# A change to a kernel

A Trainium2 kernel in raw Bass. Each change is traced through the code before it is run; then its result is given, and at the end why.

## The inputs

From the reference program:

~~~python
D_MODEL = 2048
BATCH = 1
SEQ = 256
DEPTH = 2
N_A_LAYERS = DEPTH // 2
N_B_LAYERS = DEPTH - N_A_LAYERS
SSM_WIDTH = D_MODEL // 2
SSM_GROUP = 16
SSM_GROUPS = SSM_WIDTH // SSM_GROUP
SSM_STATE = 64
DT_MIN = 0.001
DT_MAX = 0.1
N_HEADS = 16
HEAD_DIM = 128
N_KV_HEADS = 4
HEADS_PER_KV = N_HEADS // N_KV_HEADS
ATTN_WIDTH = N_HEADS * HEAD_DIM
KV_WIDTH = N_KV_HEADS * HEAD_DIM
N_BRANCH = 3
CMP_BLOCK = 32
CMP_STRIDE = 16
SEL_BLOCK = 64
N_SELECT = 16
WINDOW = 512
Q_BLOCK = 64
B_IN_WIDTH = ATTN_WIDTH * (1 + N_BRANCH) + N_BRANCH * N_HEADS
LN_EPS = 1e-5
DEEPNORM_ALPHA = (2 * DEPTH) ** 0.25
DEEPNORM_BETA = (8 * DEPTH) ** -0.25
MASK_VALUE = -1e30
FORCE_SCORE = 1e6
DEPTH_2 = 1
EPS = 1e-6
CHUNK = 64
A_HEADS = 8
A_DK = 128
A_DV = 128
A_WIDTH = A_HEADS * A_DV
B_QK_HEADS = 4
B_V_HEADS = 8
B_DK = 128
B_DV = 128
B_WIDTH = B_V_HEADS * B_DV
CONV = 4
B_CONV_CH = 2 * B_QK_HEADS * B_DK + B_WIDTH
MIX_WIDTH = A_WIDTH + B_WIDTH
P_HEADS = 8
N_KEYS = 128
P_DKEY = 256
def setup_inputs(seed=0):
    out = dict(first_inputs(seed))
    for name, value in second_inputs(seed + 1).items():
        if name != "x":
            out[name + "_2"] = value
    return out
def setup_inputs(seed=0):
    import zlib
    import numpy as np
    out = dict(_drawn_inputs(seed))
    spreads = {}
    factors = {'a_lam_re': 64.0,
     'a_lam_im': 29.016,
     'a_log_dt': 31.488,
     'a_b_re': 34.808,
     'a_b_im': 36.864,
     'a_c_re': 34.184,
     'a_c_im': 34.304,
     'a_b_glu': 61.037,
     'cmp_pos_k': 64.0,
     'cmp_pos_v': 8.0,
     'hgrn_norm_g_2': 57.886,
     'gdn_norm_g_2': 58.392,
     'final_norm_g_2': 24.596,
     'ffn_norm_g_2': 19.873}
    for name, (base, spread) in spreads.items():
        noise = np.random.default_rng([zlib.crc32(name.encode()), seed]).standard_normal(out[name].shape)
        drawn = base * np.exp(spread * noise) if base else spread * noise
        out[name] = jnp.asarray(drawn.astype(out[name].dtype))
    for name, factor in factors.items():
        out[name] = (out[name] * factor).astype(out[name].dtype)
    return out
~~~

## The kernel

This version passes the check below. Parts that the changes do not touch are left out, as marked.

~~~python
import itertools
from collections import namedtuple
from contextlib import ExitStack
import numpy as np
import concourse.bass as bass
from concourse import mybir
F32 = mybir.dt.float32
F32R = mybir.dt.float32r
BF16 = mybir.dt.bfloat16
U32 = mybir.dt.uint32
ALU = mybir.AluOpType
ACT = mybir.ActivationFunctionType
AX = mybir.AxisListType
P = 128
T = 256
TT = T // P
D = 2048
KC = D // P
PIECES = 4
PIECE = 1024
RAW = 3
SLOTS = 6
BANKS = 3
BANK = 512
# ... lines 25 to 29 left out
NCMP, CSTRIDE, CBLOCK = (T - 32) // 16 + 1, 16, 32
# ... lines 31 to 40 left out
N_A_IN, N_GLU, N_A_OUT, N_KV, N_B_IN, N_B_OUT, N_IN2, N_OUT2, N_WQ = 8, 2, 4, 12, 32, 8, 28, 8, 8
AT_A_IN = 0
AT_GLU = AT_A_IN + N_A_IN
# ... lines 44 to 54 left out
SEGMENTS = (((AT_B_IN + 8, "weights", 0),)
            + tuple((AT_B_IN + 9 + n, "weights", 8 * (n % 3) + n // 3 - n) for n in range(24))
            + ((AT_IN2, "weights", 0),)
# ... lines 58 to 63 stand in the diff
LOW0 = RING0 + RAW * PIECE
WORK0 = LOW0 + SLOTS * PIECE // 2
X_HIGH = SLOTS * PIECE
SMALL_HIGH = X_HIGH + KC * T
ROUNDED = SMALL_HIGH + 1024
KINDS = [[(i, half, kk) for i in order for half in range(2) for kk in range(KC // PIECES)]
# ... lines 70 to 72 left out
def channel_products(w, x, ws, xs):
    (wh, wl), (xh, xl) = w, x
    return ((wh[:, ws], xh[:, xs]), (wl[:, ws], tops(xh, xs.start, xs.stop)),
            (tops(wh, ws.start, ws.stop), xl[:, xs]))
def token_products(w, x, ws, xs):
# ... lines 78 to 87 stand in the diff
    def __init__(self, eng, own):
        self.eng, self.own, self.n = eng, own, {}
    def __call__(self, ins, sem=None):
        sem = self.own if sem is None else sem
# ... lines 92 to 95 left out
class Kernel:
    def __init__(self, nc, ctx, ins, out):
        self.nc, self.ctx, self.ins, self.out, self.part = nc, ctx, ins, out, []
        self.mem = ctx.enter_context(nc.sbuf_tensor("mem", [P, MEM], F32))
        self.rounded = ctx.enter_context(nc.sbuf_tensor("rounded", [P, ROUNDED], F32R))
        self.ps = ctx.enter_context(nc.psum_tensor("ps", [P, 8, BANK], F32))
        self.landed = [self.sem(f"piece_landed_{s}") for s in range(RAW)]
        self.high_done = self.sem("high_done")
        self.low_done = self.sem("low_done")
        self.multiplied = self.sem("multiplied")
        self.bank_free = self.sem("bank_free")
        self.cleared = self.sem("semaphores_cleared")
        (self.rows_done, self.rows_drained, self.first_in, self.normed, self.turned, self.flattened, self.x_high,
         self.x_low) = (self.sem("next_" + n) for n in
                        "rows_done rows_drained first_pieces normed turned flattened x_high x_low".split())
        self.kept = []
        self.issued = 0
# ... lines 113 to 116 left out
        self.spare = self.at(2 * P - WORK0, 8)
        self.part = []
    def sem(self, name):
        handle = self.nc.alloc_semaphore(name)
        self.part.append(handle)
        return handle
    def owned(self):
        own, self.part = self.part, []
# ... lines 125 to 129 left out
    def clear(self, pool, sems, past):
        pool.wait_ge(self.multiplied, past)
        for s in sems:
            pool.sem_clear(s)
        self.nc.gpsimd.memset(self.spare[:, 7:8], 0.0).then_inc(self.cleared, 1)
    def at(self, off, n):
        assert WORK0 + off + n <= MEM, (off, n)
        return self.mem[:, WORK0 + off:WORK0 + off + n]
    def split_x(self, low, at=0, n=KC * T):
        return self.rounded[:, X_HIGH + at:X_HIGH + at + n], self.at(low, n // 2).bitcast(BF16)
    def split_small(self, low, n, at=0):
        return self.rounded[:, SMALL_HIGH + at:SMALL_HIGH + at + n], self.at(low, n // 2).bitcast(BF16)
    def raw(self, s):
        return self.mem[:, RING0 + s * PIECE:RING0 + (s + 1) * PIECE]
    def parts(self, s):
        low = LOW0 + s * PIECE // 2
        return self.rounded[:, s * PIECE:(s + 1) * PIECE], self.mem[:, low:low + PIECE // 2].bitcast(BF16)
# ... lines 147 to 152 left out
    def stream(self, sp, upto, ahead=RAW):
        upto = min(PIECES * upto + ahead, PIECES * AT_EXPERTS + RAW)
        while self.issued < upto:
            i = self.issued
# ... lines 157 to 159 left out
            src = self.ins[name]
            groups = (end - i) // RAW
            if i >= RAW and groups >= 2:
                with sp.Fori(0, groups) as g:
                    for j in range(RAW):
                        sp.wait_ge(self.low_done, g * RAW + (i + j - RAW + 1))
                        sp.dma_start(self.raw(ring(i + j) % RAW),
                                     src[bass.ds(g * RAW + (i + j + shift), 1)].rearrange("a p n -> (a p) n")
                                     ).then_inc(self.landed[ring(i + j) % RAW], 16)
                self.issued += groups * RAW
            else:
                if i >= RAW:
                    sp.wait_ge(self.low_done, i - RAW + 1)
                sp.dma_start(self.raw(ring(i) % RAW), src[i + shift]).then_inc(self.landed[ring(i) % RAW], 16)
                self.issued += 1
# ... lines 175 to 181 stand in the diff
        r = ring(c)
        wh, wl = self.parts(r % SLOTS)
        dve.wait_ge(self.high_done, m * per + (c + 1))
        self.nc.vector.tensor_tensor(wl, self.raw(r % RAW), wh.bitcast(F32),
                                     ALU.subtract).then_inc(self.low_done, with_skipped(c))
# ... lines 187 to 196 left out
    def piece_products(self, c, part, bank, act, kind):
        products = channel_products if kind == "channel" else token_products
        for n, (i, half, kk) in enumerate(KINDS[part % 2]):
            kc = part * (KC // PIECES) + kk
            if kind == "channel":
                ws = slice(kk * 256 + half * P, kk * 256 + half * P + P)
# ... lines 203 to 211 left out
    def piece(self, pe, c, act, kind):
        t, part = divmod(c, PIECES)
        if part == 0:
            pe.wait_ge(self.bank_free, t + 1)
        pe.wait_ge(self.low_done, c + 1)
        self.piece_products(c, part, t % BANKS, act, kind).then_inc(self.multiplied, 1)
    def multiply(self, pe, first, n, act, kind, ready=None):
        def body(t, j, g):
            bank = (first + j) % BANKS
            pe.wait_ge(self.bank_free, g * BANKS + (first + j + 1))
            for part in range(PIECES):
                c = PIECES * (first + j) + part
                if ready is not None:
                    pe.wait_ge(ready, part + 1)
                pe.wait_ge(self.low_done, g * PIECES * BANKS + (c + 1))
                self.piece_products(c, part, bank, act, kind).then_inc(self.multiplied, 1)
        self.tiles(pe, n, body)
    def row_products(self, c, part, bank, act, tt):
        order = [(i, kk) for i, half, kk in KINDS[part % 2] if half == tt]
        for n, (i, kk) in enumerate(order):
            kc = part * (KC // PIECES) + kk
# ... lines 233 to 237 left out
    def split_and_drain(self, eng, first, n, split, emit=None):
        def pieces(c, g):
            for part in range(PIECES):
                split(eng, PIECES * (first + c) + part, g, PIECES * BANKS)
        def drain(t, j, g):
            if emit:
                eng.wait_ge(self.multiplied, g * PIECES * BANKS + PIECES * (first + j + 1))
# ... lines 245 to 278 left out
class FirstTile:
    def __init__(self, k, index, x, flat, pieces, banks):
        self.k, self.index, self.tile = k, index, FIRST_TILES[index]
        self.x, self.flat, self.pieces, self.banks = x, flat, pieces, banks
    def fetch(self, sp):
        k = self.k
        name, shift = next((name, PIECES * shift) for end, name, shift in SEGMENTS if self.tile < end)
        for part in range(PIECES):
            sp.dma_start(self.pieces[:, part * PIECE:(part + 1) * PIECE],
                         k.ins[name][k.issued + shift]).then_inc(k.first_in, 16)
# ... lines 289 to 299 left out
    def products(self, pe, tt, part):
# ... lines 301 to 305 left out
        for kk, half in itertools.product(range(KC // PIECES), range(2)):
            w_at, x_at = part * PIECE + kk * 256 + half * P, (part * (KC // PIECES) + kk) * T + tt * P
            to = half * 256 + tt * P
            mm = k.nc.tensor.matmul(k.ps[:, self.tile % BANKS, to:to + P], self.pieces[:, w_at:w_at + P],
                                    self.flat[:, x_at:x_at + P], start=(tt == 0 and part == 0 and kk == 0 and half == 0),
                                    stop=(tt == 1 and part == PIECES - 1 and kk == KC // PIECES - 1 and half == 1),
                                    skip_group_check=True)
# ... lines 313 to 319 left out
    def high(self, act, part):
        k, cols = self.k, slice(part * 1024, part * 1024 + 1024)
        act.wait_ge(k.flattened, 8 * self.index + 4 + part + 1)
        k.nc.scalar.copy(self.x[0][:, cols], self.flat[:, cols]).then_inc(k.x_high, 1)
    def low(self, dve, part):
        k, cols = self.k, slice(part * 1024, part * 1024 + 1024)
        dve.wait_ge(k.x_high, PIECES * self.index + part + 1)
        k.nc.vector.tensor_tensor(self.x[1][:, cols], self.flat[:, cols], self.x[0][:, cols].bitcast(F32),
                                  ALU.subtract).then_inc(k.x_low, 1)
    def x_ready(self, pe, part):
        pe.wait_ge(self.k.x_low, PIECES * self.index + part + 1)
class Residual:
# ... lines 332 to 336 left out
    def pieces(self, j):
        at = PIECES * (self.first + j)
# ... lines 339 to 341 left out
    def fetch(self, sp, upto):
        for i, (to, name, layer) in enumerate(self.loads):
            self.k.stream(sp, self.first + 2 + 2 * i, ahead=0)
            src = self.k.ins[name]
            sp.dma_start(to, src if layer is None else src[layer]).then_inc(self.rows_in, 16)
        self.k.stream(sp, upto, ahead=0)
# ... lines 348 to 350 left out
    def multiply(self, pe):
        k, t = self.k, self.first + self.n - 1
        k.multiply(pe, self.first + 1, self.n - 2, self.act, "token")
        for tt in range(TT):
            pe.wait_ge(k.bank_free, t + 1 + 2 * tt)
            for part in range(PIECES):
                c = PIECES * t + part
                if tt == 0:
                    pe.wait_ge(k.low_done, c + 1)
                mm = k.row_products(c, part, self.row_bank(tt), self.act, tt)
                if tt:
                    mm.then_inc(k.multiplied, 1)
            if tt == 0:
                mm.then_inc(k.rows_done, 1)
    def row_bank(self, tt):
        return (self.first + self.n - 1 + 2 * tt) % BANKS
    def last_rows(self, dve, v, tt):
        k, n = self.k, self.n
        t = self.first + n - 1
        at = tt * D + (n - 1) * 256
        if tt == 0:
            dve.wait_ge(k.rows_done, self.index)
        else:
            dve.wait_ge(k.multiplied, PIECES * (t + 1))
# ... lines 375 to 387 left out
        at = tt * D + j * 256
# ... lines 389 to 405 left out
    def high(self, act):
        k, n = self.k, self.n
        a = k.stepper(act, k.astep)
        def squares(j):
            act.wait_ge(k.bank_free, self.drained(j))
            for tt in range(TT):
                self.square(a, tt, j)
        for j in range(n):
            for c in self.pieces(j):
                k.high(act, c)
            if self.scale == 1.0 and j >= 2:
                squares(j - 2)
        if self.scale == 1.0:
            squares(n - 2)
        k.nc.scalar.activation(k.spare[:, 4:6], k.spare[:, 0:2], ACT.Sqrt)
    def low(self, dve):
        k, n = self.k, self.n
        v = k.stepper(dve, k.vstep)
        def rows(a, j):
            return a.rearrange("p (a n) -> p a n", a=TT)[:, :, j * 256:(j + 1) * 256]
        for j in range(n):
            for c in self.pieces(j):
                k.low(dve, c)
            if j:
                t = self.first + j - 1
                dve.wait_ge(k.multiplied, PIECES * (t + 1))
                k.nc.vector.scalar_tensor_tensor(
                    out=rows(self.dst, j - 1), in0=rows(self.x, j - 1), scalar=self.scale,
                    in1=k.ps[:, t % BANKS, :].rearrange("p (a n) -> p a n", a=TT), op0=ALU.mult,
                    op1=ALU.add).then_inc(k.bank_free, 1)
                if self.scale != 1.0:
                    dve.wait_ge(k.bank_free, self.drained(j - 1))
                    for tt in range(TT):
                        at = 6 * n * tt + 6 * (j - 1)
                        own = tt * D + (j - 1) * 256
                        v(k.nc.vector.bn_stats(self.stats[:, at:at + 6], self.dst[:, own:own + 256]))
MAGIC = float(3 << 22)
TWO_PI = (6.28125, 0.00193500518798828125, 3.0199159819e-07)
STEP = 4
NG = T // STEP
S5_TMP, S5_M0, S5_UZ, S5_COS, S5_SIN, S5_PAR = 0, 2048, 4096, 8192, 10240, 12288
# ... lines 447 to 450 left out
def s5_mixer(k):
    nc, ps, ins = k.nc, k.ps, k.ins
    uz = k.at(S5_UZ, 4096)
    x_raw = k.at(S5_BT, 4096)
# ... lines 455 to 462 left out
    b2 = k.at(S5_B2, 2048)
    magz = b2
    bt = [k.at(S5_BT + 2048 * l, 2048) for l in range(STEP)]
    ct = [k.at(S5_CT + 2048 * d, 2048) for d in range(STEP + 1)]
    cos3, sin3 = (k.at(o, 2048).rearrange("p (i t) -> p i t", t=NG) for o in (S5_COS, S5_SIN))
# ... lines 468 to 475 left out
    gel_parts, yy_parts = k.split_x(S5_GLOW, 0, 2048), k.split_x(S5_YLOW, 2048, 2048)
    rows, dst = k.at(8192, 4096), k.at(12288, 4096)
    xs, z_done, g_high, g_low, sig_done, y_done, y_high, y_low = (k.sem(n) for n in (
        "x_rows z_silu g_high g_low sigmoids y_gated y_high y_low").split())
    rows_in, stats = k.sem("ln_rows"), k.at(LN_ST, 48)
    G0, A0, N_GA = PIECES * AT_GLU, PIECES * AT_A_OUT, PIECES * (N_GLU + N_A_OUT)
# ... lines 482 to 488 stand in the diff
        return a[64 * f:64 * f + 64, 1024 * part:1024 * part + 1024].rearrange("p (i c) -> p i c", c=32)[
            :, :, 16 * f:16 * f + 16]
    def dense_of(a, part, f):
        return a[64 * f:64 * f + 64, 512 * part:512 * part + 512].rearrange("p (i c) -> p i c", c=16)
    SPREADS = (bb, b2, b2, b2, ct[1], ct[2], ct[3], ct[4])
    powers, turned, b_copied, c_powers = (k.sem(n) for n in "b_powers b_turned b_copied c_powers".split())
# ... lines 495 to 499 left out
    s_sum, s_read, m_sum, decay, decay_wide, m_copied, m_ready, h_ready, y_sum, gelu_done = (k.sem("s5_" + n) for n in (
        "group_sums sums_read kernels_sum decay decay_wide kernels_copied kernels_ready states_ready y_sum gelu").split())
    S_BANK, Y_BANK = (4, 0), (4, 6)
    y_at = lambda j: ps[:, Y_BANK[j // 4] + (j % 4) // 2, (j % 2) * T:(j % 2) * T + T]
    def high(act, n):
        act.wait_ge(x_in[n], 16)
        nc.scalar.copy(xh[:, n * 1024:(n + 1) * 1024], x_raw[:, n * 1024:(n + 1) * 1024]).then_inc(x_high, 1)
    def sync(sp):
# ... lines 508 to 516 stand in the diff
        k.stream(sp, AT_KV, ahead=0)
    def scalar(act):
# ... lines 519 to 541 stand in the diff
                    ins = nc.scalar.copy(dense_of(out, part, f), own(src, part, f))
            ins.then_inc(sem, 1)
        def expand(n):
# ... lines 545 to 547 left out
            if n in (2, 3):
                act.wait_ge(turned, 4 * n)
            for part in range(2):
# ... lines 551 to 558 stand in the diff
                act.wait_ge(turned, 4 * l + n + 1)
                nc.scalar.copy(bt[l][:, n * BANK:(n + 1) * BANK], ps[:, 4 + n, :]).then_inc(b_copied, 1)
        def beside(t):
            if t == 2:
                expand(0)
            if t >= 4:
                turned_out(t - 4)
            if t >= 5:
# ... lines 567 to 573 stand in the diff
            act.wait_ge(k.multiplied, PIECES * (t + 1))
            dst, src = uz[:, t * BANK:(t + 1) * BANK], ps[:, t % BANKS, :]
            if t < N_A_IN // 2:
                dst = dst.rearrange("p (b l n) -> p b l n", b=2, l=STEP)
                src = src.rearrange("p (b n l) -> p b l n", b=2, l=STEP)
            nc.scalar.copy(dst, src).then_inc(k.bank_free, 1)
            if t == 1:
                make_dense(c_dense, ct[0], c_in_dense)
            if t == 2:
                expand(1)
        zero = k.spare[:, 0:1]
# ... lines 585 to 595 left out
        for h in range(2):
            for s in range(4):
                rows = slice(32 * s, 32 * s + 32)
                dst = mats[h].rearrange("p (n c) -> p n c", c=P)[rows, :, 32 * s:32 * s + 32]
                src = ps[rows, 2 + h, :].rearrange("p (n c) -> p n c", c=32)
                nc.scalar.copy(dst, src).then_inc(m_copied, 1)
        act.wait_ge(skip_in, 16)
# ... lines 603 to 612 left out
        for h in range(2):
            act.wait_ge(y_sum, 2 * h + 2)
            for n in range(2):
                j = 4 * h + 2 * n
                dst = gel[:, j * T:(j + 2) * T].rearrange("p (b n l) -> p b l n", b=2, l=STEP)
                src = ps[:, Y_BANK[h] + n, :].rearrange("p (b l n) -> p b l n", b=2, l=STEP)
                nc.scalar.activation(dst, src, ACT.Gelu_apprx_tanh).then_inc(gelu_done, 1)
# ... lines 620 to 623 left out
        for n in range(N_GLU):
            more(4 if n == 0 else 2)
            t = AT_GLU + n
            act.wait_ge(k.multiplied, PIECES * (t + 1))
# ... lines 628 to 634 left out
            nc.scalar.copy(half(yy_parts[0], n), half(yy, n)).then_inc(y_high, 1)
# ... lines 636 to 638 left out
    def tensor(pe):
        def turn(l):
            src = (bb, b2)[min(l, 1)]
            if l == 0:
                pe.wait_ge(consts, 16)
# ... lines 644 to 682 left out
        def outputs(h, sp):
# ... lines 684 to 686 left out
            for jj in range(4):
                j = 4 * h + jj
                for l in range(STEP):
                    for c in range(2):
                        for s in (2 * sp, 2 * sp + 1):
                            i = 4 * j + s
                            at = c * BANK + ((s % 2) * 4 + jj) * NG
                            mm = nc.tensor.matmul(y_at(j)[32 * s:32 * s + 32, l * NG:(l + 1) * NG],
                                                  ct[l + 1][:, c * 1024 + i * 32:c * 1024 + i * 32 + 32],
                                                  hs[u][:, at:at + NG], start=False,
                                                  stop=(j % 2 == 1 and l == STEP - 1 and c == 1),
                                                  skip_group_check=True)
            mm.then_inc(y_sum, 1)
        def gated_pieces(first, n, parts, low, glu):
            for t in range(first, first + n):
                pe.wait_ge(k.bank_free, t + 1)
                for part in range(PIECES):
                    piece = PIECES * t + part
                    pe.wait_ge(k.low_done, piece + 1)
                    pe.wait_ge(low, 1 + part // 2)
                    for i, kk, sub in itertools.product(range(3), range(ECH // PIECES), range(4 if glu else 2)):
                        c = part * (ECH // PIECES) + kk
                        if glu:
                            out = ps[:, t % BANKS + 3 * (sub // 2), (sub % 2) * T:(sub % 2) * T + T]
                            a, b = channel_products(k.parts(piece % SLOTS), parts,
                                                    slice(kk * 512 + sub * P, kk * 512 + sub * P + P),
                                                    slice(c * T, (c + 1) * T))[i]
                        else:
                            out = ps[:, t % BANKS + 3 * sub, :]
                            a, b = token_products(k.parts(piece % SLOTS), parts, slice(kk * 512, (kk + 1) * 512),
                                                  slice(c * T + sub * P, c * T + sub * P + P))[i]
                        mm = nc.tensor.matmul(out, a, b, start=(c == 0 and i == 0 and (not glu or sub % 2 == 0)),
# ... lines 719 to 725 stand in the diff
        pe.wait_ge(b_copied, 4 * STEP)
        sums(0)
        pe.wait_ge(k.bank_free, AT_A_IN + 6 + BANKS)
        kernels()
        pe.wait_ge(k.bank_free, AT_A_IN + N_A_IN + BANKS)
# ... lines 731 to 739 left out
        gated_pieces(AT_A_OUT, N_A_OUT - 1, yy_parts, y_low, False)
        t = AT_A_OUT + N_A_OUT - 1
        pe.wait_ge(k.bank_free, t + 1)
        for sub in range(TT):
            for part in range(PIECES):
                piece = PIECES * t + part
                if sub == 0:
                    pe.wait_ge(k.low_done, piece + 1)
                for i, kk in itertools.product(range(3), range(ECH // PIECES)):
                    c = part * (ECH // PIECES) + kk
                    a, b = token_products(k.parts(piece % SLOTS), yy_parts, slice(kk * 512, (kk + 1) * 512),
                                          slice(c * T + sub * P, c * T + sub * P + P))[i]
                    mm = nc.tensor.matmul(ps[:, t % BANKS + 3 * sub, :], a, b, start=(c == 0 and i == 0),
                                          stop=(c == ECH - 1 and i == 2))
                if sub:
                    mm.then_inc(k.multiplied, 1)
            if sub == 0:
                mm.then_inc(k.rows_done, 1)
    def gpsimd(pool):
        for a in (bb, ct[1], ct[2], ct[3], ct[4]):
            nc.gpsimd.memset(a, 0.0).then_inc(cleared, 1)
    def vector(dve):
        v = k.stepper(dve, k.vstep)
# ... lines 763 to 770 stand in the diff
        def x_low_of(n):
# ... lines 772 to 779 stand in the diff
        v(ts_(q["n"], q["x"], 1.0 / (2 * np.pi), MAGIC, ALU.mult, ALU.add))
        v(ts_(q["n"], q["n"], -MAGIC, None, ALU.add))
        v(stt(out=q["r"], in0=q["n"], scalar=-TWO_PI[0], in1=q["x"], op0=ALU.mult, op1=ALU.add))
        for part in TWO_PI[1:]:
            v(stt(out=q["r"], in0=q["n"], scalar=-part, in1=q["r"], op0=ALU.mult, op1=ALU.add))
        v(ts_(q["r"], q["r"], 3.1415925, -3.1415925, ALU.min, ALU.max))
        v(ts_(q["half"], q["r"], 0.5, None, ALU.mult), angle)
        v(tt(q["inv"], q["lr"], q["lr"], ALU.mult))
# ... lines 788 to 796 stand in the diff
        v(tt(q["ar"], q["mag"], q["c"], ALU.mult))
        v(tt(q["ai"], q["mag"], q["s"], ALU.mult))
# ... lines 799 to 812 left out
        def turn_by(n, src, re, im, conjugate=False, lows=0):
# ... lines 814 to 816 left out
            (o_r, o_i), (s_r, s_i) = ((r3(a[:, 0:512]), r3(a[:, 512:])) for a in (out, src))
# ... lines 818 to 917 left out
        for h, part in itertools.product(range(2), range(2)):
# ... lines 919 to 972 left out
ATT_SRC, GATE_LOW, ATT_OUT, OUTS = ATT + 1024, ATT + 4992, ATT + 3776, 7
# ... lines 974 to 983 left out
        mm = k.nc.tensor.matmul(out[:, tt * width:tt * width + n], x[:, c * T + tt * P:c * T + tt * P + P],
                                w[:, c * n:(c + 1) * n], start=(c == 0), stop=(c == KC - 1))
    return mm
FLAT1, FIRST1, FLAT2, FIRST2, FLAT3, FIRST3 = 6144, 33152, 4096, 14336, 28160, 14336
def attention(k, before):
    nc, ps = k.nc, k.ps
    hT = k.split_x(H1_LOW)
# ... lines 991 to 1001 left out
    src = [k.at(ATT_SRC + CBLOCK * n_cmp * i, CBLOCK * n_cmp) for i in range(2)]
# ... lines 1003 to 1017 left out
     o_read, z_ready, y_ready, full, split) = (k.sem("att_" + n) for n in (
         "masks cmp_scores cmp_raised cmp_exp cmp_norm scores_ready max_ready probs_ready turned cmp_turned "
         "turned_copied cmp_copied out_ready out_read z_ready y_ready y_turned y_high").split())
# ... lines 1021 to 1032 left out
        at = (tile + g // 2) * BANK + kb * 256 + (g % 2) * HD
        return kv[:, at:at + HD]
    low = k.sem("att_y_low")
# ... lines 1036 to 1051 left out
        at = [PIECES]
# ... lines 1053 to 1107 left out
        for part in range(PIECES - 1):
# ... lines 1109 to 1114 left out
        for part in range(PIECES):
# ... lines 1116 to 1180 left out
        at = [PIECES]
# ... lines 1182 to 1206 left out
        def copy(i):
            tt, h = STEPS[i]
            act.wait_ge(turned, i + 1)
            if i >= 2:
                act.wait_ge(o_ready, i - 1)
            n = 2 * (tt + 1) * P
            nc.scalar.copy(probT[i % 2][:, 0:n], ps[:, 5, 0:n]).then_inc(pt_ready, 1)
# ... lines 1214 to 1237 left out
        for part in range(PIECES):
# ... lines 1239 to 1289 left out
        at = [PIECES]
# ... lines 1291 to 1332 left out
        def copy(i):
            tt, h = STEPS[i]
            s = st[i % 2]
            if i >= 2:
                dve.wait_ge(o_read, i - 1)
            dve.wait_ge(e_ready, i + 1)
            v(nc.vector.reciprocal(s[:, 6:8], s[:, 4:6]))
            v(tt_(s[:, 8:10], s[:, 6:8], gate[:, tt * 48 + 16 + h:tt * 48 + 48:16], ALU.mult))
            dve.wait_ge(c_turned, i + 1)
            v(nc.vector.tensor_copy(cT[i % 2][0:NCMP, :], ps[0:NCMP, 6 + i % 2, 384:512]), ct_ready)
# ... lines 1343 to 1362 left out
        for part in range(PIECES):
# ... lines 1364 to 1418 left out
PRB, QKV, TOK = 14336, 18432, 22528
CM, UM, TM, QM = 14336, 6144, 18432, 20480
NM, AM, QKT = 26624, 28672, 30720
MASKS, GDN_SMALL, BA, W_BETA, BETA_LOW = 32768, 34176, 34752, 34784, 35040
HG_LG, HG_TRI, GAINS, NORM_ST, HG_FAC, SQ = 35168, 35232, 35264, 35520, 35680, 35744
XN_LOW = 36896
# ... lines 1425 to 1434 left out
def second_mixers(k, before):
    nc, ps = k.nc, k.ps
    xT = k.split_x(XN_LOW)
# ... lines 1438 to 1446 left out
    src, qkv, tok, cw = k.at(PRB, 4096), k.at(QKV, 4096), k.at(TOK, 4096), k.at(GDN_SMALL, 64)
# ... lines 1448 to 1460 left out
    half = lambda a, f: a[:, f * 1024:(f + 1) * 1024]
# ... lines 1462 to 1494 left out
    squared, mean, root, gated, full, split = (k.sem("gn_" + n) for n in
# ... lines 1496 to 1500 left out
    low = k.sem("mix_low")
# ... lines 1502 to 1516 left out
    def tensor(pe):
        at = [PIECES]
# ... lines 1519 to 1552 left out
        for part in range(PIECES):
# ... lines 1554 to 1558 left out
        for part in range(PIECES):
# ... lines 1560 to 1701 left out
        def turn_mix(i):
# ... lines 1703 to 1707 left out
            for c in range(2):
                for tt in range(TT):
                    kc = 2 * b + c
# ... lines 1711 to 1728 left out
        at = [PIECES]
# ... lines 1730 to 1779 left out
        for part in range(PIECES):
# ... lines 1781 to 1913 left out
        part = k.at(W_BETA, T)
# ... lines 1915 to 1925 left out
    def vector(dve):
        v = k.stepper(dve, k.vstep)
        tt_, ts_, stt = nc.vector.tensor_tensor, nc.vector.tensor_scalar, nc.vector.scalar_tensor_tensor
        at = [PIECES]
# ... lines 1930 to 1979 left out
        for part in range(PIECES):
# ... lines 1981 to 2172 left out
        def gate(i, tt, at=0, n=1024):
# ... lines 2174 to 2216 left out
        def mix_low(i):
            b = MIX_TURN[i]
            dve.wait_ge(split, i + 1)
            tt_(ml[:, b * BANK:(b + 1) * BANK], ps[:, MIX_BANKS[i], :],
                mh[:, b * BANK:(b + 1) * BANK].bitcast(F32), ALU.subtract).then_inc(low, 1)
# ... lines 2222 to 2234 left out
WG, HN_LOW, YACC = 0, 32768, H3
# ... lines 2236 to 2255 left out
def peer(k, before):
    nc, ps = k.nc, k.ps
    hT = k.split_x(HN_LOW)
    h3, hn, f_st = k.at(H3, 4096), k.at(0, 4096), k.at(FFN_ST, 64)
    k.h3_rows = nc.dram_tensor("h3_rows", (P, TT * D), F32, kind="Internal").ap()
    k.spilled, f_mean, f_root = (k.sem("fn_" + n) for n in "rows_spilled means roots".split())
    tile = FirstTile(k, 2, hT, k.at(FLAT3, 4096), k.at(FIRST3, 4096), (4, 5, 6, 7))
    final, f_rows = k.at(10240, 4096), k.at(8192, 2048)
    fin_in, fin_squared, fin_mean, fin_root, fin_recip, fin_scaled, out_first, out_second, out_stored = (
        k.sem("fin_" + n) for n in "rows squares means roots reciprocals scaled first second stored".split())
    fin = k.at(6144, 64)
    packed, pack_done = k.at(WG, 2048).bitcast(BF16), k.sem("ex_packed")
    v_tops = [k.at(WG + 2048 + PIECE // 2 * part, PIECE // 2).bitcast(BF16) for part in range(SLOTS)]
# ... lines 2269 to 2271 left out
    at = lambda i, n=512: k.at(TOPS + 512 * i, n)
# ... lines 2273 to 2283 left out
    gparts = [k.split_small(P + 256 * i - WORK0, 512, 512 * i) for i in range(2)]
# ... lines 2285 to 2287 left out
    rows_ready, last_row, cols_ready, product, placed, merged = (k.sem("gm_" + n) for n in (
        "rows_ready last_row_ready cols_ready product placed merged").split())
    stored, gelu_done, gated, g_high, g_low, y_full, y_free, reloaded = (k.sem("ex_" + n) for n in (
        "stored gelu_done gated g_high g_low y_full y_free rows_reloaded").split())
    E0 = PIECES * AT_EXPERTS
    WITH_UP = PAIRS - LEAD
    BODY, UNROLLED = 6, 2
    rounds = WITH_UP // BODY
    PER = 2 * PIECES * BODY
# ... lines 2297 to 2325 left out
    def sync(sp):
        def load(c, tile, part, m=0, looped=False):
            sp.wait_ge(k.low_done, m * PER + (c - RAW + 1))
            at_ = PIECES * tile + part
            src = (k.ins["experts"][bass.ds(m * PER + at_, 1)].rearrange("a p n -> (a p) n") if looped
                   else k.ins["experts"][at_])
            sp.dma_start(k.raw(c % RAW), src).then_inc(k.landed[c % RAW], 16)
        def step(j, m, looped):
            if j == WITH_UP + 4:
                sp.dma_start(f_rows, k.ins["final_norm_g_2"]).then_inc(fin_in, 16)
            if j < WITH_UP:
                for part in range(PIECES):
# ... lines 2338 to 2345 left out
        k.stream(sp, AT_EXPERTS, ahead=0)
# ... lines 2347 to 2356 left out
    def tensor(pe):
# ... lines 2358 to 2366 left out
            mm.then_inc(sums, 1)
        def up_piece(c, part, bank, m=0, looped=False):
            pe.wait_ge(k.low_done, m * PER + (c + 1))
            for n, (i, half, kk) in enumerate(KINDS[part % 2]):
                kc = part * (KC // PIECES) + kk
                a, b = channel_products(k.parts(c % SLOTS), hT,
                                        slice(kk * 256 + half * P, kk * 256 + half * P + P),
                                        slice(kc * T, (kc + 1) * T))[i]
                if looped and i == 1:
                    b = packed[:, kc * T:(kc + 1) * T]
                mm = nc.tensor.matmul(ps[:, bank, half * T:half * T + T], a, b,
                                      start=(part == 0 and n == 0),
                                      stop=(part == PIECES - 1 and n == len(KINDS[0]) - 1), skip_group_check=True)
            mm.then_inc(k.multiplied, 1)
# ... lines 2381 to 2405 left out
        def gates(n):
# ... lines 2407 to 2417 left out
            mm.then_inc(product, 1)
        def down(j, m, looped):
# ... lines 2420 to 2423 left out
            for part in range(PIECES):
                c = v_piece(j, part)
                pe.wait_ge(k.low_done, m * PER + (c + 1))
                for tt in range(TT):
# ... lines 2428 to 2430 left out
                                   LAST_WAIT[2 * part + tt])
                    elif j < WITH_UP and (looped or n >= 4):
                        pe.wait_ge(y_free, m * 8 * BODY + (n - 3))
                    bank = 4 + n % 4 if j < WITH_UP else LAST_BANK[2 * part + tt]
                    for i, half in itertools.product((0, 1, 2) if tt == 0 else (2, 1, 0), range(2)):
                        a, b = token_products(k.parts(c % SLOTS), gparts[j % 2],
                                              slice(half * BANK, (half + 1) * BANK),
                                              slice(half * T + tt * P, half * T + tt * P + P))[i]
                        if i == 2 and dense(j, m):
                            b = v_tops[c % SLOTS][:, half * BANK:(half + 1) * BANK]
                        mm = nc.tensor.matmul(ps[:, bank, :], a, b,
                                              start=(j <= WITH_UP and half == 0 and i == 2 * tt),
                                              stop=((j < WITH_UP or j == PAIRS - 1) and half == 1 and
                                                    i == 2 - 2 * tt),
                                              skip_group_check=True)
                    mm.then_inc(k.multiplied if tt else y_full, 1)
# ... lines 2447 to 2454 left out
        for part in range(PIECES - 1):
# ... lines 2456 to 2459 left out
        for part in range(PIECES):
# ... lines 2461 to 2476 left out
        piece = 0
# ... lines 2478 to 2483 left out
    def scalar(act):
        a = k.stepper(act, k.astep)
        early = iter(range(E0, E0 + PIECES * (LEAD + 1)))
        def high(n):
            for _, c in zip(range(n), early):
                k.high(act, c)
        def copy(h):
            act.wait_ge(sums, h + 1)
            nc.scalar.copy(sc.rearrange("p (t n) -> p t n", t=TT)[:, :, h * 256:(h + 1) * 256],
                           ps[:, 3 + h % 5, :].rearrange("p (t n) -> p t n", t=TT)).then_inc(copied, 1)
        def gelu(c, bank, m=0):
            act.wait_ge(k.multiplied, m * PER + (c + 1))
# ... lines 2496 to 2498 left out
        def row(n):
# ... lines 2500 to 2502 left out
            if n >= 3:
                act.wait_ge(product, n - 2)
# ... lines 2505 to 2510 left out
                           ps[:, GATE_BANK[n % 3], :].rearrange("p (j i) -> p j i", i=P)[:, :, 2 * STORED:]
                           ).then_inc(placed, 1)
        def top(j, part, m):
            c = v_piece(j, part)
            act.wait_ge(g_low, BODY * (UNROLLED - 1) + 4)
            act.wait_ge(k.landed[c % RAW], (m * (PER // RAW) + (ring(c) // RAW + 1)) * 16)
            act.wait_ge(k.multiplied, m * PER + (c - SLOTS + 1))
            nc.scalar.copy(v_tops[c % SLOTS], k.raw(c % RAW))
        def step(j, m, looped):
            if looped or 1 <= j <= WITH_UP:
                gelu(u_piece(j + LEAD - 1, PIECES - 1), (j + LEAD - 1) % 3, m)
            act.wait_ge(gated, m * BODY + (j + 1))
            if looped or j >= 2:
                act.wait_ge(k.multiplied, m * PER + (v_piece(j - 2, PIECES - 1) + 1))
            nc.scalar.copy(gparts[j % 2][0], w[:, bass.ds(m * (512 * BODY) + j * 512, 512)]).then_inc(g_high, 1)
            if j < WITH_UP:
                for part in range(PIECES):
                    if dense(j, m):
                        top(j, part, m)
                    k.high(act, v_piece(j, part), m, PER)
            if j < PAIRS - 1:
                for part in range(PIECES):
                    if j >= WITH_UP:
                        top(j + 1, part, m)
                    k.high(act, v_piece(j, PIECES) + part, m, PER)
            if j == BODY - 1 and not looped:
                act.wait_ge(g_low, 4)
                for part in range(PIECES):
                    cols = slice(part * PIECE, (part + 1) * PIECE)
                    nc.scalar.copy(packed[:, cols], tops(hT[0], cols.start, cols.stop)).then_inc(pack_done, 1)
        for tt in range(TT):
            before.last_squares.last_squares(act, a, tt)
# ... lines 2543 to 2549 left out
        for part in range(PIECES):
# ... lines 2551 to 2553 left out
        for h in range(PH):
# ... lines 2555 to 2561 left out
            act.wait_ge(k.multiplied, PIECES * (AT_WQ + h + 1))
            nc.scalar.copy(qry[:, h * BANK:(h + 1) * BANK], ps[:, (AT_WQ + h) % BANKS, :]).then_inc(k.bank_free, 1)
            if h:
                copy(h - 1)
        for j in range(STORED):
            high(PIECES)
            act.wait_ge(k.multiplied, u_piece(j, PIECES - 1) + 1)
# ... lines 2569 to 2574 left out
        piece = 0
# ... lines 2576 to 2603 left out
        nc.scalar.mul(final[:, D:D + 3 * BANK], final[:, D:D + 3 * BANK], fin[:, 15:16]).then_inc(out_second, 1)
    def vector(dve):
# ... lines 2606 to 2608 left out
        def low(n):
            for _, c in zip(range(n), early):
                k.low(dve, c)
# ... lines 2612 to 2629 left out
        for at_, i0, ni, nj in SECTIONS:
            v(ts_(starts[:, i0:i0 + ni], k.iota[:, 0:ni], float(nj), float(at_), ALU.mult, ALU.add))
        v(nc.vector.memset(limit, 31))
        for part in range(PIECES):
# ... lines 2634 to 2653 left out
        for at_, i0, ni, nj in SECTIONS:
# ... lines 2655 to 2668 left out
        half = n_rows // 2
# ... lines 2670 to 2745 left out
        def step(j, m, looped):
# ... lines 2747 to 2750 left out
            high, low_ = gparts[j % 2]
# ... lines 2752 to 2829 left out
def host_arrays(v):
    f = np.float32
    v = {name: np.asarray(a) for name, a in v.items()}
    def tiles(w, width):
        kk, n = w.shape
# ... lines 2835 to 2850 left out
    b_in, w2 = v["b_w_in"][0], v["w_in_2"][0]
# ... lines 2852 to 2855 left out
    weights = [tiles(v["a_w_in"][0], 256), tiles(v["a_w_glu"][0], 512), tiles(v["a_w_out"][0], 512),
# ... lines 2857 to 2900 left out
def build(nc, shapes):
    ins = {name: nc.dram_tensor(name, shape, F32, kind="ExternalInput").ap() for name, shape in shapes.items()}
# ... lines 2903 to 2913 left out
~~~

## The check

Each version is built for the chip and then run in the instruction-level simulator with its race detector on. The run must end, and the outputs must be finite and agree with the reference within bounds. A version can fail by a data race, a semaphore race, a deadlock, NaN or inf, wrong values, a read of memory that it has not written, or a refusal by the build. The simulator fills memory that was never written with NaN and refuses most reads of bytes that still belong to an earlier tile.

## Change 1, to the kernel above

~~~diff
--- before.py
+++ after.py
@@ -58,6 +58,8 @@
             + tuple((AT_IN2 + end, "weights", at - first) for first, end, at in IN2_TURNS)
             + ((AT_EXPERTS, "weights", 0), (N_TILES, "experts", -AT_EXPERTS)))
 FIRST_TILES = (AT_KV, AT_IN2, AT_WQ)
+PLAIN = 1
+WHOLE_TILES = (*range(PLAIN), *FIRST_TILES)
 MEM = 45776
 CONSTS = 656
 RING0 = CONSTS
@@ -78,10 +80,10 @@
     return tuple((b, a) for a, b in channel_products(w, x, ws, xs))
 Stage = namedtuple("Stage", "sync tensor scalar vector gpsimd last_rows last_squares", defaults=(None,) * 3)
 def ring(c):
-    return c - PIECES * sum(c >= PIECES * (t + 1) for t in FIRST_TILES)
+    return c - PIECES * sum(c >= PIECES * (t + 1) for t in WHOLE_TILES)
 def place_before(c):
     before = c - SLOTS
-    return before - PIECES * sum(before < PIECES * (t + 1) <= c for t in FIRST_TILES)
+    return before - PIECES * sum(before < PIECES * (t + 1) <= c for t in WHOLE_TILES)
 def with_skipped(c):
     return 1 + PIECES * (c + 1 in [PIECES * t for t in FIRST_TILES])
 class Steps:
@@ -175,7 +177,7 @@
     def high(self, act, c, m=0, per=0):
         r = ring(c)
         act.wait_ge(self.landed[r % RAW], (m * (per // RAW) + (r // RAW + 1)) * 16)
-        if c >= SLOTS:
+        if r >= SLOTS:
             act.wait_ge(self.multiplied, m * per + (place_before(c) + 1))
         self.nc.scalar.copy(self.parts(r % SLOTS)[0], self.raw(r % RAW)).then_inc(self.high_done, with_skipped(c))
     def low(self, dve, c, m=0, per=0):
@@ -482,7 +484,10 @@
     half = lambda a, h: a[:, 1024 * h:1024 * h + 1024]
     x_in = [k.sem(f"x_landed_{n}") for n in range(PIECES)]
     x_high, x_low = k.sem("x_high"), k.sem("x_low")
-    loaded, consts, bc_in, skip_in = (k.sem(n) for n in "s5_params consts_landed s5_matrices s5_channels".split())
+    plain_in = [k.sem(f"plain_pieces_landed_{n}") for n in range(PLAIN * PIECES)]
+    plain = [k.at(o, 4096) for o in (S5_UZ, S5_COS)]
+    loaded, consts, b_in, c_in, skip_in = (k.sem(n) for n in
+                                           "s5_params consts_landed s5_b s5_c s5_channels".split())
     dt_ready, angle, trig, negated, cleared, b_in_dense, c_in_dense, dense_ready, expanded = (k.sem(n) for n in (
         "dt_ready angle_ready trig_ready c_negated cleared b_dense c_dense dense_ready expanded").split())
     def own(a, part, f):
@@ -508,9 +513,13 @@
         for n in range(PIECES):
             sp.dma_start(x_raw[:, n * 1024:(n + 1) * 1024],
                          ins["x_t"][:, n * 1024:(n + 1) * 1024]).then_inc(x_in[n], 16)
-            if n < RAW:
-                sp.dma_start(k.raw(n), ins["weights"][n]).then_inc(k.landed[n], 16)
-                k.issued += 1
+            sp.dma_start(plain[0][:, n * PIECE:(n + 1) * PIECE], ins["weights"][n]).then_inc(plain_in[n], 16)
+        for o, name in ((0, "s5_c_re"), (1024, "s5_c_im")):
+            sp.dma_start(ct[0][:, o:o + 1024], ins[name]).then_inc(c_in, 16)
+        for n in range(PIECES, PLAIN * PIECES):
+            at_ = (n - PIECES) * PIECE
+            sp.dma_start(plain[1][:, at_:at_ + PIECE], ins["weights"][n]).then_inc(plain_in[n], 16)
+        k.issued = PLAIN * PIECES
         k.stream(sp, AT_GLU, ahead=2 * RAW)
         sp.wait_ge(h_ready, 4)
         sp.dma_start(rows, ins["x_rows"]).then_inc(xs, 16)
@@ -519,23 +528,20 @@
         a = k.stepper(act, k.astep)
         act.dma_start(par, ins["s5_states"]).then_inc(loaded, 16)
         for o, name in ((0, "s5_b_re"), (1024, "s5_b_im")):
-            act.dma_start(b2[:, o:o + 1024], ins[name]).then_inc(bc_in, 16)
+            act.dma_start(b2[:, o:o + 1024], ins[name]).then_inc(b_in, 16)
         act.dma_start(k.at(-WORK0, 256), ins["consts"]).then_inc(consts, 16)
-        for o, name in ((0, "s5_c_re"), (1024, "s5_c_im")):
-            act.dma_start(ct[0][:, o:o + 1024], ins[name]).then_inc(bc_in, 16)
         act.dma_start(small[:, 0:16], ins["s5_channels"]).then_inc(skip_in, 16)
         act.wait_ge(loaded, 16)
         nc.scalar.activation(q["dt"], q["ldt"], ACT.Exp).then_inc(dt_ready, 1)
-        for n in range(2):
-            high(act, n)
-            k.high(act, n)
+        high(act, 0)
         act.wait_ge(angle, 1)
         a(nc.scalar.activation(q["mag"], q["lrdt"], ACT.Exp))
         a(nc.scalar.activation(q["s"], q["r"], ACT.Sin))
         a(nc.scalar.activation(q["sh"], q["half"], ACT.Sin), trig)
-        for n in range(2, PIECES):
+        for n in range(1, PIECES):
             high(act, n)
-            k.high(act, n)
+        for c in range(PLAIN * PIECES, (PLAIN + 1) * PIECES):
+            k.high(act, c)
         def make_dense(out, src, sem):
             for part in range(2):
                 for f in range(2):
@@ -551,8 +557,9 @@
                 for f in range(2):
                     last = nc.scalar.copy(own(SPREADS[n], part, f), dense_of(dense_at[n], part, f))
             last.then_inc(expanded, 1)
-        act.wait_ge(bc_in, 64)
+        act.wait_ge(b_in, 32)
         make_dense(dense[1], b2, b_in_dense)
+        act.wait_ge(c_in, 32)
         a(nc.scalar.mul(ct[0][:, 1024:], ct[0][:, 1024:], -1.0), negated)
         def turned_out(l):
             for n in range(4):
@@ -567,7 +574,7 @@
                 expand(t - 3)
         for t in range(N_A_IN):
             for c in range(PIECES):
-                if t + 1 < N_A_IN:
+                if PLAIN <= t < N_A_IN - 1:
                     k.high(act, PIECES * (t + 1) + c)
                 if c == 1:
                     beside(t)
@@ -719,7 +726,19 @@
                                               stop=(c == ECH - 1 and i == 2 and (not glu or sub % 2 == 1)),
                                               skip_group_check=True)
                     mm.then_inc(k.multiplied, 1)
-        k.multiply(pe, AT_A_IN, 4, xT, "channel", ready=x_low)
+        for t in range(PLAIN):
+            pe.wait_ge(k.bank_free, t + 1)
+            for part in range(PIECES):
+                pe.wait_ge(x_in[part], 16)
+                pe.wait_ge(plain_in[PIECES * t + part], 16)
+                for kk, half_ in itertools.product(range(KC // PIECES), range(2)):
+                    w_at, kc = part * PIECE + kk * 256 + half_ * P, part * (KC // PIECES) + kk
+                    mm = nc.tensor.matmul(ps[:, t, half_ * 256:half_ * 256 + 256], plain[t][:, w_at:w_at + P],
+                                          x_raw[:, kc * T:(kc + 1) * T], start=(part == 0 and kk == 0 and half_ == 0),
+                                          stop=(part == PIECES - 1 and kk == KC // PIECES - 1 and half_ == 1),
+                                          skip_group_check=True)
+                mm.then_inc(k.multiplied, 1)
+        k.multiply(pe, AT_A_IN + PLAIN, 4 - PLAIN, xT, "channel", ready=x_low)
         for l in range(STEP):
             turn(l)
             k.multiply(pe, AT_A_IN + 4 + l, 1, xT, "channel")
@@ -763,8 +782,10 @@
         for _ in range(BANKS):
             v(nc.vector.memset(k.spare[:, 0:4], 0.0), k.bank_free)
         del v.n[id(k.bank_free)]
+        nc.vector.memset(k.spare[:, 4:5], 0.0).then_inc(k.low_done, PLAIN * PIECES)
+        nc.vector.memset(k.spare[:, 5:6], 0.0).then_inc(k.high_done, PLAIN * PIECES)
         tt, ts_, stt = nc.vector.tensor_tensor, nc.vector.tensor_scalar, nc.vector.scalar_tensor_tensor
-        pieces = iter(range(PIECES * AT_A_IN, PIECES * (AT_A_IN + N_A_IN)))
+        pieces = iter(range(PIECES * (AT_A_IN + PLAIN), PIECES * (AT_A_IN + N_A_IN)))
         def low(n):
             for _, c in zip(range(n), pieces):
                 k.low(dve, c)
@@ -772,8 +793,6 @@
             dve.wait_ge(x_high, n + 1)
             cols = slice(n * 1024, (n + 1) * 1024)
             tt(xl[:, cols], x_raw[:, cols], xh[:, cols].bitcast(F32), ALU.subtract).then_inc(x_low, 1)
-        x_low_of(0)
-        low(1)
         dve.wait_ge(dt_ready, 1)
         v(tt(q["lrdt"], q["lr"], q["dt"], ALU.mult))
         v(tt(q["x"], q["li"], q["dt"], ALU.mult))
@@ -788,9 +807,8 @@
         v(tt(q["t1"], q["li"], q["li"], ALU.mult))
         v(tt(q["inv"], q["inv"], q["t1"], ALU.add))
         v(nc.vector.reciprocal(q["inv"], q["inv"]))
-        for n in range(1, PIECES):
+        for n in range(PIECES):
             x_low_of(n)
-            low(1)
         dve.wait_ge(trig, 1)
         v(tt(q["c"], q["sh"], q["sh"], ALU.mult))
         v(ts_(q["c"], q["c"], -2.0, 1.0, ALU.mult, ALU.add))
~~~

### Trace

1. Hunks in order.
 - Adds `PLAIN = 1` and `WHOLE_TILES = (0, AT_KV, AT_IN2, AT_WQ)`.
 - `ring` and `place_before` now skip tile 0 too. `with_skipped` stays on FIRST_TILES.
 - `high` tests `r >= SLOTS`.
 - New semaphores are `plain_in` (4), `b_in` and `c_in`. `plain` lies over S5_UZ and S5_COS.
 - Sync loads tile 0 into `plain[0]`, loads C into `ct[0]`, and sets `issued = 4`.
 - Scalar waits `b_in` and `c_in`, moves the x copies, raises pieces 4..7 early, and starts in-loop highs at t = 1.
 - Tensor runs tile 0 as an fp32 matmul from `plain` and `x_raw` into bank 0.
 - Vector adds 4 to `low_done` and `high_done` by memset, starts pieces at 4, and takes x_low later.

2. Tile 0 operands. `plain[0][:, n*PIECE:...]` is written by DMA with `plain_in[n]` += 16. PE waits 16 for each part and also waits `x_in[part]`. The columns are `part*1024 + kk*256 + half*128`, the same as within `piece_products`, and x is `kc*T`. Both operands are F32 in SBUF, as in `FirstTile.products`. The output is 256 columns per half of bank 0. `start` is set only on part 0, kk 0, half 0. The Trainium skill's PSUM page says this clears the bits of the whole bank, so half 1's first write overwrites. This closes.

3. Does the drain overwrite `plain[0]` too early? `uz[:, 0:512]` is written after `multiplied >= 4`, and the fourth increment comes after all of part 3's matmuls. Later uz tiles wait for 8 and more. The last increment of tile 0 orders every read, so this closes as well.

4. First trips of the stream. With issued = 4, pieces 4, 5, 6 wait `low_done >= 2, 3, 4`, which the memset's +4 meets, and they land in raw 0, 1, 2 since ring is 0, 1, 2. Piece 7 has ring 3, raw 0, and waits 5, which is `low(4)`. Scalar waits `landed[0] >= 16` for ring 0 and 32 for ring 3. The counts agree.

5. Can `high_done` be met by mixed increments? The DVE memset adds 4 and Scalar adds 1 for piece 4. Scalar issues `k.high(act, 4)` only after `act.wait_ge(angle, 1)`, and `angle` is raised by a DVE instruction behind both memsets in the DVE's strict FIFO. `low(4)` waits 5. The wait on `angle` orders the two sources.

6. Slot reuse near the start. Pieces 4..9 have ring 0..5 and need no wait. Piece 10 has ring 6, slot 0, `place_before` 4, and waits `multiplied >= 5`, which is piece 4 done. Good.

7. x order. Scalar does high(0), waits angle, raises trig, then does high(1..3). DVE raises angle, does x_low 0..3, then waits trig. There is no cycle. Scalar's `k.high` of 7 needs `low(4)`. The DVE's next `low` calls are in lines left out, so a cycle there stays undecided.

8. Every consumer of the ring slots must follow the new `ring`. Producers: `high` and `low` use `self.parts(r % SLOTS)` with `r = ring(c)`. Consumer in the GLU and output stages: `gated_pieces` has `channel_products(k.parts(piece % SLOTS), ...)` and `token_products(k.parts(piece % SLOTS), ...)`, with `piece = PIECES * t + part`. The diff does not alter these lines. Is `piece % 6` equal to `ring(piece) % 6`?
 - Before: GLU starts at tile 8 and no skipped tile precedes it, so ring(32) = 32, slot 2 on both sides.
 - After: ring(32) = 28, slot 4 is written, and PE reads 32 % 6 = slot 2.
 - Middle: piece 40 has ring 36, slot 0 written and slot 4 read.
 - Last A_OUT tile: tile 13, piece 55 has ring 51, slot 3 written and slot 1 read.
 The slots differ for every piece, because the shift is 4.

9. What does slot 2 hold when PE reads it for piece 32? PE has `low_done >= 33`. Slot 2 was last filled by ring 26, which is piece 30, a tile-7 weight of the input projection. Its next filler is ring 32, which is piece 36. The bytes are written, so they are finite but wrong.

10. Is the write of piece 36 ordered after PE's read for piece 32? `high(36)` waits `landed[2]` and `multiplied >= place_before(36)+1 = 31`. Its DMA waits `low_done >= 34`. PE's read for piece 32 completes with `multiplied` 33. Nothing in the guard reaches 33, so the Scalar write of slot 2 is not ordered by the ring with that read. Could Scalar's own loop order it? It calls `more(4 if n == 0 else 2)` before `act.wait_ge(k.multiplied, PIECES * (t + 1))`, so highs run ahead of the tile's drain wait. The body of `more` is left out, but the guard allows the overlap. `low(36)` on the DVE writes the low half of the slot after `high_done` alone, also against PE's reads. The same holds for each c: its read slot belongs to piece c+4, guarded only by `multiplied >= c-1`.

11. The expert stage has the same form. It uses `k.raw(c % RAW)` and `landed[c % RAW]` in `load`, and `k.parts(c % SLOTS)` in `up_piece` and `down`. Before, three skipped tiles shifted ring by 12, a multiple of 6 and 3. Now the shift is 16, so raw differs by 1 and slots by 4. Scalar would wait on a `landed` semaphore that another piece's DMA raises. A load would also go into a raw slot whose reader has not been waited for. This is a second fault, met later.

12. Forecast. Step 8's wrong slot is certain on every schedule and gives wrong numbers at the end. The same mismatch removes the order between PE's reads and the Scalar and Vector refills, already in the first GLU tile. The race detector should report that before any output is compared. The tile 0 path itself looks sound. The expected first failure is a data race on the split slots, with wrong values as the nearest alternative.

Verdict before the run: it fails with a data race (chance of passing: 4 in 100).

### Result

The version failed with a data race.

~~~text
RaceCondition: Single-core race (core 0)
WRITE(rounded) without proper synchronization with prior op READ(rounded) which is PE instruction #1385, but this WRITE is only synchronized with PE instructions through #1384.
Prior Instruction I-3320 :  PE Matmult wait:S[g_low]>=1 out=[dt.float32@ps_set+1024:[[4096, 128], [1, 256]]] in=[dt.float32r@rounded_set+6144:[[11264, 128], [1, 256]], dt.float32r@rounded_set+2048:[[11264, 128], [1, 128]]] start_tensor_calc=True stop_tensor_calc=False tile_size=(128, 128) tile_position=(0, 0) 
Current Instruction I-20999 : ACT TensorCopy wait:S[multiplied]>=31 out=[dt.float32r@rounded_set+2048:[[11264, 128], [1, 1024]]] in=[dt.float32@mem_set+2704:[[45776, 128], [1, 1024]]]  update:S[high_done]++1
~~~

## Trying a fix

Steps 8 to 10 found it: ACT's `multiplied>=31` write at `rounded`+2048 is piece 36's `high` into slot 2, and PE #1385 reads slot 2 there for piece 32. Every printed consumer needs `ring`, including step 11's expert `load`, `top`, `up_piece` and `down`.

~~~diff
--- before.py
+++ after.py
@@ -716,10 +716,10 @@
                         if glu:
                             out = ps[:, t % BANKS + 3 * (sub // 2), (sub % 2) * T:(sub % 2) * T + T]
-                            a, b = channel_products(k.parts(piece % SLOTS), parts,
+                            a, b = channel_products(k.parts(ring(piece) % SLOTS), parts,
                                                     slice(kk * 512 + sub * P, kk * 512 + sub * P + P),
                                                     slice(c * T, (c + 1) * T))[i]
                         else:
                             out = ps[:, t % BANKS + 3 * sub, :]
-                            a, b = token_products(k.parts(piece % SLOTS), parts, slice(kk * 512, (kk + 1) * 512),
+                            a, b = token_products(k.parts(ring(piece) % SLOTS), parts, slice(kk * 512, (kk + 1) * 512),
                                                   slice(c * T + sub * P, c * T + sub * P + P))[i]
                         mm = nc.tensor.matmul(out, a, b, start=(c == 0 and i == 0 and (not glu or sub % 2 == 0)),
@@ -767,5 +767,5 @@
                 for i, kk in itertools.product(range(3), range(ECH // PIECES)):
                     c = part * (ECH // PIECES) + kk
-                    a, b = token_products(k.parts(piece % SLOTS), yy_parts, slice(kk * 512, (kk + 1) * 512),
+                    a, b = token_products(k.parts(ring(piece) % SLOTS), yy_parts, slice(kk * 512, (kk + 1) * 512),
                                           slice(c * T + sub * P, c * T + sub * P + P))[i]
                     mm = nc.tensor.matmul(ps[:, t % BANKS + 3 * sub, :], a, b, start=(c == 0 and i == 0),
@@ -2348,5 +2348,5 @@
             src = (k.ins["experts"][bass.ds(m * PER + at_, 1)].rearrange("a p n -> (a p) n") if looped
                    else k.ins["experts"][at_])
-            sp.dma_start(k.raw(c % RAW), src).then_inc(k.landed[c % RAW], 16)
+            sp.dma_start(k.raw(ring(c) % RAW), src).then_inc(k.landed[ring(c) % RAW], 16)
         def step(j, m, looped):
             if j == WITH_UP + 4:
@@ -2388,5 +2388,5 @@
             for n, (i, half, kk) in enumerate(KINDS[part % 2]):
                 kc = part * (KC // PIECES) + kk
-                a, b = channel_products(k.parts(c % SLOTS), hT,
+                a, b = channel_products(k.parts(ring(c) % SLOTS), hT,
                                         slice(kk * 256 + half * P, kk * 256 + half * P + P),
                                         slice(kc * T, (kc + 1) * T))[i]
@@ -2452,5 +2452,5 @@
                     bank = 4 + n % 4 if j < WITH_UP else LAST_BANK[2 * part + tt]
                     for i, half in itertools.product((0, 1, 2) if tt == 0 else (2, 1, 0), range(2)):
-                        a, b = token_products(k.parts(c % SLOTS), gparts[j % 2],
+                        a, b = token_products(k.parts(ring(c) % SLOTS), gparts[j % 2],
                                               slice(half * BANK, (half + 1) * BANK),
                                               slice(half * T + tt * P, half * T + tt * P + P))[i]
@@ -2532,7 +2532,7 @@
             c = v_piece(j, part)
             act.wait_ge(g_low, BODY * (UNROLLED - 1) + 4)
-            act.wait_ge(k.landed[c % RAW], (m * (PER // RAW) + (ring(c) // RAW + 1)) * 16)
+            act.wait_ge(k.landed[ring(c) % RAW], (m * (PER // RAW) + (ring(c) // RAW + 1)) * 16)
             act.wait_ge(k.multiplied, m * PER + (c - SLOTS + 1))
-            nc.scalar.copy(v_tops[c % SLOTS], k.raw(c % RAW))
+            nc.scalar.copy(v_tops[c % SLOTS], k.raw(ring(c) % RAW))
         def step(j, m, looped):
             if looped or 1 <= j <= WITH_UP:
~~~

Producer and consumer then name the same slot, so piece 32 sits in slot 4 and its refill, piece 38, waits `multiplied >= 33`. In the expert loop `PER` is 48, a multiple of 6, so `ring(c)` stays right on every round; `v_tops` keeps its own consistent index. The remaining risk is a left-out line that still takes a piece number modulo `RAW` or `SLOTS`, or an expert count the race hid. That leaves a pass likely. Chance of passing: 82 in 100.

The patched version passed the check.

The run confirms that the race is gone and that no left-out line breaks the check, though the patched version was not run on a chip. The patch cures the fault: readers now name the slots that `high` and `low` fill, and the existing guards cover them. It adds no wait and keeps the whole change. The expert edits were not tested alone. Step 11 did not name `top`, which has the same mismatch, and `load` is a writer, not a consumer: it now fills the raw slot that `high` and `low` read. `v_tops[c % SLOTS]` needs no mending, because writer and reader share that index.

## Why change 1 failed

The rule comes from the code: the reader's slot must be the writer's, since the refill guard counts pieces by the writer's slots. Before the change, the shift in `ring` was 0 in the GLU and output stages and 12 in the expert stage, so a plain modulo matched. By the code, a chip would multiply wrong weights on any schedule, race or none (not run).

The trace in hindsight. Steps 8 and 10 decided it. Step 10's closing "each c" is too wide: if AT_KV is tile 14, as the order of the stages implies, pieces 56 to 59 bypass the ring, so the slot read for c = 52 to 55 is refilled by piece c+8, still under guard c-1.

Step 10 rested partly on the left-out body of `more`. The message settles that nothing there orders the write. Step 7 left the later `low` calls open; the passing run shows no deadlock there. Step 11's expert-stage fault (shift 16: raw off by 1, slots by 4) was not reached in the failing run, and the patched version has it repaired. The wrong values of steps 8 and 9 were not observed, because the race was reported first.

To carry over. When a change alters the function that maps a piece to its ring slot, search every reader and writer that computes the slot by its own modulo, and compare both numbers for one piece after each skipped tile. An old match may hold only because the shift was zero or a multiple of the slot count.
